# Output transposes moved to VectorE 32x32 blocks plus SBUF-to-SBUF DMA, gate broadcast in split float32r, and an adjusted DMA cost in the list scheduler

A Trainium2 kernel in Tile, reviewed for correctness before it was run.

## The reference

~~~python
import math
import jax, jax.numpy as jnp
from jax import lax
import numpy as np
D_MODEL = 1024
BATCH = 1
SEQ = 1024
DEPTH = 1
N_MIXERS = 2
NORM_EPS = 1e-6
GLA_HEADS = 4
GLA_DK = D_MODEL // 2
GLA_DV = D_MODEL
GLA_DK_HEAD = GLA_DK // GLA_HEADS
GLA_DV_HEAD = GLA_DV // GLA_HEADS
GLA_RANK = 16
GLA_TAU = 16.0
GLA_CHUNK = 64
GLA_IN = 2 * GLA_DK + GLA_DV + GLA_RANK + GLA_DV
DSW_HEADS = 16
DSW_HEAD_DIM = D_MODEL // DSW_HEADS
DSW_WIDTH = DSW_HEADS * DSW_HEAD_DIM
DSW_GROUPS = ((128, 1), (512, 4), (2048, 16))
N_GROUPS = len(DSW_GROUPS)
DSW_IN = N_GROUPS * 3 * DSW_WIDTH + DSW_WIDTH
REL_BUCKETS = 32
REL_MAX_DIST = 2048
kernel_name = "hybrid_gla_dilated_swa_adaln"
def rmsnorm(x, g):
    x32 = x.astype(jnp.float32)
    y = x32 * lax.rsqrt(jnp.mean(x32 * x32, axis=-1, keepdims=True) + NORM_EPS)
    return y.astype(x.dtype) * g
def t5_causal_bucket(n):
    max_exact = REL_BUCKETS // 2
    nf = np.maximum(n, 1).astype(np.float32)
    large = max_exact + (np.log(nf / max_exact) / math.log(REL_MAX_DIST / max_exact)
                         * (REL_BUCKETS - max_exact)).astype(np.int32)
    large = np.minimum(large, REL_BUCKETS - 1)
    return np.where(n < max_exact, n, large).astype(np.int32)
def gla_mixer(h, w_in, w_alpha, b_alpha, norm_g, w_out):
    B, S, _ = h.shape
    H, dk, dv, C = GLA_HEADS, GLA_DK_HEAD, GLA_DV_HEAD, GLA_CHUNK
    nc = S // C
    proj = h @ w_in
    q, k, v, g_lr, r = jnp.split(
        proj, [GLA_DK, 2 * GLA_DK, 2 * GLA_DK + GLA_DV, 2 * GLA_DK + GLA_DV + GLA_RANK], axis=-1)
    log_a = jax.nn.log_sigmoid((g_lr @ w_alpha + b_alpha).astype(jnp.float32)) / GLA_TAU
    def chunks(t, d):
        return t.astype(jnp.float32).reshape(B, nc, C, H, d).transpose(0, 3, 1, 2, 4)
    q = chunks(q, dk) * (dk ** -0.5)
    k = chunks(k, dk)
    v = chunks(v, dv)
    b = jnp.cumsum(chunks(log_a, dk), axis=3)
    mid = b[:, :, :, C // 2:C // 2 + 1]
    a_intra = jnp.einsum('bhnid,bhnjd->bhnij', q * jnp.exp(b - mid), k * jnp.exp(mid - b))
    causal = jnp.tril(jnp.ones((C, C), dtype=bool))
    a_intra = jnp.where(causal, a_intra, 0.0)
    o = jnp.einsum('bhnij,bhnje->bhnie', a_intra, v)
    b_last = b[:, :, :, -1:]
    kv = jnp.einsum('bhnjd,bhnje->bhnde', k * jnp.exp(b_last - b), v)
    decay = jnp.exp(b_last[:, :, :, 0])
    def step(state, inp):
        dec, kv_n = inp
        return dec[..., None] * state + kv_n, state
    _, states = lax.scan(step, jnp.zeros((B, H, dk, dv), jnp.float32),
                         (decay.transpose(2, 0, 1, 3), kv.transpose(2, 0, 1, 3, 4)))
    o = o + jnp.einsum('bhnid,nbhde->bhnie', q * jnp.exp(b), states)
    o = o.transpose(0, 2, 3, 1, 4).reshape(B, S, H, dv)
    o = rmsnorm(o, norm_g)
    o = o.reshape(B, S, GLA_DV).astype(h.dtype) * jax.nn.silu(r)
    return o @ w_out
def dilated_group_attn(q, k, v, rel_bias, window, dil):
    B, S, H, Dh = q.shape
    span = window // dil
    L = S // dil
    nb = -(-L // span)
    Lp = nb * span
    def to_sub(t):
        t = t.reshape(B, L, dil, H, Dh).transpose(0, 2, 3, 1, 4)
        return jnp.pad(t, ((0, 0), (0, 0), (0, 0), (0, Lp - L), (0, 0)))
    def banded(t):
        tp = jnp.pad(to_sub(t), ((0, 0), (0, 0), (0, 0), (span, 0), (0, 0)))
        prev = tp[:, :, :, :Lp].reshape(B, dil, H, nb, span, Dh)
        cur = tp[:, :, :, span:].reshape(B, dil, H, nb, span, Dh)
        return jnp.concatenate([prev, cur], axis=-2)
    qs = to_sub(q).reshape(B, dil, H, nb, span, Dh)
    kb, vb = banded(k), banded(v)
    qi = np.arange(span)[:, None]
    kj = np.arange(2 * span)[None, :]
    steps = qi + span - kj
    in_window = (steps >= 0) & (steps <= span)
    bucket = t5_causal_bucket(np.clip(steps, 0, span) * dil)
    bias = rel_bias[bucket].transpose(2, 0, 1).astype(jnp.float32)
    first_block = (np.arange(nb) == 0)[:, None, None]
    mask = in_window[None] & (~first_block | (kj >= span)[None])
    logits = jnp.einsum('bdhnqe,bdhnke->bdhnqk', qs, kb).astype(jnp.float32) * (Dh ** -0.5)
    logits = jnp.where(mask, logits + bias[:, None], -jnp.inf)
    lse = jax.nn.logsumexp(logits, axis=-1)
    p = jnp.exp(logits - lse[..., None])
    o = jnp.einsum('bdhnqk,bdhnke->bdhnqe', p.astype(vb.dtype), vb)
    o = o.reshape(B, dil, H, Lp, Dh)[:, :, :, :L].transpose(0, 3, 1, 2, 4).reshape(B, S, H, Dh)
    lse = lse.reshape(B, dil, H, Lp)[:, :, :, :L].transpose(0, 3, 1, 2).reshape(B, S, H)
    return o, lse
def dilated_mixer(h, w_in, w_out, rel_bias):
    B, S, _ = h.shape
    proj = h @ w_in
    qkv = proj[..., :N_GROUPS * 3 * DSW_WIDTH].reshape(B, S, N_GROUPS, 3, DSW_HEADS, DSW_HEAD_DIM)
    gate = proj[..., N_GROUPS * 3 * DSW_WIDTH:]
    outs, lses = [], []
    for g, (window, dil) in enumerate(DSW_GROUPS):
        o, lse = dilated_group_attn(qkv[:, :, g, 0], qkv[:, :, g, 1], qkv[:, :, g, 2],
                                    rel_bias, window, dil)
        outs.append(o)
        lses.append(lse)
    w = jax.nn.softmax(jnp.stack(lses, axis=0), axis=0)
    o = jnp.sum(w[..., None] * jnp.stack(outs, axis=0).astype(jnp.float32), axis=0)
    o = o.reshape(B, S, DSW_WIDTH).astype(h.dtype) * jax.nn.silu(gate)
    return o @ w_out
def setup_inputs(seed: int = 0) -> dict:
    key = jax.random.key(seed)
    ks = jax.random.split(key, 16)
    n_gla = (DEPTH + N_MIXERS - 1) // N_MIXERS
    n_dsw = DEPTH // N_MIXERS
    nrm = jax.random.normal
    f32 = jnp.float32
    return {
        "x": nrm(ks[0], (BATCH, SEQ, D_MODEL), f32),
        "c": nrm(ks[1], (BATCH, D_MODEL), f32),
        "ada_w": nrm(ks[2], (DEPTH, D_MODEL, 3 * D_MODEL), f32) * D_MODEL ** -0.5,
        "ada_b": nrm(ks[3], (DEPTH, 3 * D_MODEL), f32) * 0.02,
        "norm_g": 1.0 + 0.05 * nrm(ks[4], (DEPTH, D_MODEL), f32),
        "gla_w_in": nrm(ks[5], (n_gla, D_MODEL, GLA_IN), f32) * D_MODEL ** -0.5,
        "gla_w_alpha": nrm(ks[6], (n_gla, GLA_RANK, GLA_DK), f32) * GLA_RANK ** -0.5,
        "gla_b_alpha": nrm(ks[7], (n_gla, GLA_DK), f32) * 0.1,
        "gla_norm_g": 1.0 + 0.05 * nrm(ks[8], (n_gla, GLA_DV_HEAD), f32),
        "gla_w_out": nrm(ks[9], (n_gla, GLA_DV, D_MODEL), f32) * GLA_DV ** -0.5,
        "dsw_w_in": nrm(ks[10], (n_dsw, D_MODEL, DSW_IN), f32) * D_MODEL ** -0.5,
        "dsw_w_out": nrm(ks[11], (n_dsw, DSW_WIDTH, D_MODEL), f32) * DSW_WIDTH ** -0.5,
        "rel_bias": nrm(ks[12], (REL_BUCKETS, DSW_HEADS), f32) * 0.5,
        "final_g": 1.0 + 0.05 * nrm(ks[13], (D_MODEL,), f32),
    }
def reference(x, c, ada_w, ada_b, norm_g, gla_w_in, gla_w_alpha, gla_b_alpha, gla_norm_g,
              gla_w_out, dsw_w_in, dsw_w_out, rel_bias, final_g):
    c_act = jax.nn.silu(c)
    for i in range(DEPTH):
        mod = c_act @ ada_w[i] + ada_b[i]
        shift, scale, gate = jnp.split(mod, 3, axis=-1)
        h = rmsnorm(x, norm_g[i]) * (1.0 + scale[:, None]) + shift[:, None]
        j = i // N_MIXERS
        if i % N_MIXERS == 0:
            y = gla_mixer(h, gla_w_in[j], gla_w_alpha[j], gla_b_alpha[j], gla_norm_g[j], gla_w_out[j])
        else:
            y = dilated_mixer(h, dsw_w_in[j], dsw_w_out[j], rel_bias)
        x = x + gate[:, None] * y
    return rmsnorm(x, final_g)
_drawn_inputs = setup_inputs
def setup_inputs(seed=0):
    import zlib
    import numpy as np
    out = dict(_drawn_inputs(seed))
    spreads = {}
    factors = {}
    for name, (base, spread) in spreads.items():
        noise = np.random.default_rng([zlib.crc32(name.encode()), seed]).standard_normal(out[name].shape)
        drawn = base * np.exp(spread * noise) if base else spread * noise
        out[name] = __import__('jax').numpy.asarray(drawn.astype(out[name].dtype))
    for name, factor in factors.items():
        out[name] = (out[name] * factor).astype(out[name].dtype)
    return out
~~~

## The kernel before

This version passed the check below.

~~~python
import math
import concourse.bass as bass
import concourse.tile as tile
from concourse import mybir
from concourse._compat import with_exitstack
F32 = mybir.dt.float32
F32R = mybir.dt.float32r
U8 = mybir.dt.uint8
AF = mybir.ActivationFunctionType
ALU = mybir.AluOpType
D = 1024
NT = 8
NH = 4
EPS = 1e-6
QS = 128 ** -0.5
LAG = 4
WARM = (7, 17, 4, 3)
TICK = 3.4133
SILU = "silu_and_others"
LNEXP = "natural_log_exp_and_others"
class Program:
    LAT = {"pe": 0.19, "act": 0.15, "dve": 0.13, "pool": 0.12, "sync": 0.95, "dma": 0.95}
    P = {"off": 8.0, "pad": 3.0}
    def __init__(self, nc):
        self.eng = {"pe": nc.tensor, "act": nc.scalar, "dve": nc.vector, "pool": nc.gpsimd, "sync": nc.sync}
        self.ops, self.acc, self.prev, self.last, self.dead = [], {}, {}, {}, set()
        self.pe_time = 0.0
        self.first_loads = True
    def engine(self, name):
        return _Engine(self, name)
    def tile(self, pool, tag, shape, dt, name):
        t = pool.tile(shape, dt, name=name, tag=tag)
        k = t.tensor.name
        self.prev[k] = self.last.get((id(pool), tag))
        self.last[id(pool), tag] = k
        self.acc[k] = []
        return t
    def region(self, ap):
        k = ap.tensor.name
        if k not in self.acc:
            return None
        (ps, n), free = ap.ap[0], ap.ap[1:]
        cols = 1
        for st, m in reversed(free):
            if st:
                cols = (1 << m) - 1 if (st, cols) == (1, 1) else sum(cols << (st * i) for i in range(m))
        return k, ap.offset // ps, ap.offset // ps + n, cols << (ap.offset % ps)
    def cost(self, e, m, out, ins, kw):
        n = 1
        for d in out.shape[1:]:
            n *= d
        psum = any(a.space == bass.MemoryType.PSUM for a in ins + [out])
        if m == "dma_start":
            return n * out.shape[0] * 4 / 360e3
        if e == "pe":
            if m == "transpose":
                return 0.11
            k = 1 if ins[0].dtype == F32R else 4
            return 0.0135 + n * k / 2400 if n > 1 else 0.22
        if e == "act":
            return (0.05 if psum else 0.09) + n / 1200 + (0.2 if "accum_out" in kw else 0) + \
                (0.095 * sum(hasattr(kw.get(a, 0), "tensor") for a in ("scale", "bias")))
        if e == "dve":
            fast = m in ("tensor_copy", "tensor_scalar", "memset") and not psum
            return (0.13 if "scalar" in m else 0.068) + n * (0.52 if fast else 1.042) / 1000
        if m != "tensor_tensor":
            return 0.08 + n * 0.8 / 1000
        return 0.46 if kw.get("op") == ALU.pow else 0.11 + n * 2.1 / 1000
    def add(self, e, m, args, kw):
        aps = [a for a in list(args) + list(kw.values()) if hasattr(a, "tensor")]
        i = len(self.ops)
        out, ins = aps[0], aps[1:]
        op = dict(i=i, e=e, m=m, call=(args, kw), cost=self.cost(e, m, out, ins, kw), pred={}, held=set(), pos=self.pe_time, rank=None)
        big = [a for a in ins if a.space != bass.MemoryType.PSUM and len(a.shape) > 1 and a.shape[-1] > 1]
        fast = m in ("tensor_copy", "tensor_scalar") and out.space != bass.MemoryType.PSUM
        op["lock"] = bool(e == "pool" and big or e == "dve" and (len(big) > 1 or big and fast))
        if m == "dma_start" and self.first_loads:
            op["rank"] = i - 1e6
        wr = [out] + ([kw["accum_out"]] if "accum_out" in kw else [])
        rd = [a for a in ins if not any(a is w for w in wr)]
        for w, group in ((True, wr), (False, rd)):
            for ap in group:
                r = self.region(ap)
                if r is None:
                    continue
                k = r[0]
                for j, jw, q in self.acc[k]:
                    if j == i:
                        continue
                    bank = ap.space == bass.MemoryType.PSUM and self.ops[j]["e"] != e
                    hit = (w or jw) and q[1] < r[2] and r[1] < q[2] and q[3] & r[3]
                    if bank or hit:
                        op["pred"][j] = True
                assert k not in self.dead, (k, m)
                if self.prev[k]:
                    self.dead.add(self.prev[k])
                    for j, _, _ in self.acc[self.prev[k]]:
                        op["pred"][j] = True
                self.acc[k].append((i, w, r))
        if e == "pe":
            self.pe_time += op["cost"]
        self.ops.append(op)
        return i
    def hold(self, then, *firsts):
        for i in firsts:
            assert i < then
            self.ops[then]["held"].add(i)
            self.ops[then]["pred"].setdefault(i, True)
    def schedule(self):
        ops = self.ops
        succ = [[] for _ in ops]
        for o in ops:
            for j in o["pred"]:
                succ[j].append(o["i"])
        def lat(a, b):
            if a["m"] == "dma_start":
                return self.LAT["dma"]
            if a["e"] == b["e"] and a["i"] in b["held"]:
                return 0.0
            return 0.0 if a["e"] == "pe" and b["e"] == "pe" else self.LAT[a["e"]]
        for o in reversed(ops):
            lst = o["pos"] if o["e"] == "pe" else o["pos"] + self.P["off"]
            for j in succ[o["i"]]:
                lst = min(lst, ops[j]["lst"] - lat(o, ops[j]) - o["cost"])
            o["lst"], o["key"] = lst, lst if o["rank"] is None else o["rank"]
        left = [len(o["pred"]) for o in ops]
        ready = [0.0] * len(ops)
        avail = {e: [] for e in self.eng}
        free = {e: 0.7 for e in self.eng}
        free["pe"] = -9.0
        dma_free = ring = 0.0
        port = {"dve": 0.0, "pool": 0.0}
        done = [0.0] * 8
        cols, table = {}, SILU
        for o in ops:
            if not left[o["i"]]:
                avail[o["e"]].append(o["i"])
        order = []
        ranked = [o["i"] for o in ops if o["rank"] is not None and o["e"] == "sync"]
        ranked = [-1] + ranked[::-1]
        while True:
            best = None
            for e, a in avail.items():
                a = [i for i in a if e != "sync" or ops[i]["rank"] is None or i == ranked[-1]]
                if a:
                    t = max(free[e], min(ready[i] for i in a))
                    if best is None or t < best[0]:
                        best = (t, e, a)
            if best is None:
                break
            t, e, a = best
            i = min((i for i in a if ready[i] <= t), key=lambda i: (ops[i]["key"], i))
            avail[e].remove(i)
            if i == ranked[-1]:
                ranked.pop()
            o = ops[i]
            if o["m"] == "dma_start":
                t = max(t, done[-8])
                ring = max(ring, t) + 0.475
                free[e] = ring if e == "sync" else t + 0.06
                dma_free = end = max(dma_free, ring + 0.65) + o["cost"]
                done.append(end + self.LAT["dma"])
            else:
                c = o["cost"]
                if e == "pe":
                    tick = int(t / TICK)
                    cols[tick] = cols.get(tick, 0) + (c * 2400 if o["call"][0][0].shape[-1] > 1 else 0)
                    if cols.get(tick - 1, 0) < 3072 or tick < 4 and cols.get(tick - 2, 0) < 3072:
                        c *= 2
                if e == "act":
                    f = o["call"][0][2]
                    want = SILU if f == AF.Silu else LNEXP if f in (AF.Exp, AF.Ln) else table
                    o["load"] = want if want != table else None
                    c += 1.28 if want != table else 0
                    table = want
                if o["lock"]:
                    t = max(t, port["pool" if e == "dve" else "dve"])
                    port[e] = t + c
                free[e] = end = t + c
            o["t"] = t
            order.append(o)
            for j in succ[i]:
                ready[j] = max(ready[j], end + lat(o, ops[j]))
                left[j] -= 1
                if not left[j]:
                    avail[ops[j]["e"]].append(j)
        assert len(order) == len(ops)
        return order
    def issue(self):
        for o in self.schedule():
            if o.get("load"):
                self.eng["act"].preload_act_table_set(o["load"])
            getattr(self.eng[o["e"]], o["m"])(*o["call"][0], **o["call"][1])
class _Engine:
    def __init__(self, prog, name):
        self.prog, self.name = prog, name
    def __getattr__(self, m):
        return lambda *args, **kw: self.prog.add(self.name, m, args, kw)
@with_exitstack
def gla_block(ctx, tc, x, c, ada_w, ada_b, norm_g, w_in, w_alpha, b_alpha, gn_g, w_out, final_g, out):
    nc = tc.nc
    prog = Program(nc)
    pe, act, dve, pool, sync = (prog.engine(e) for e in ("pe", "act", "dve", "pool", "sync"))
    sb = ctx.enter_context(tc.tile_pool(name="sb", bufs=1))
    ps = ctx.enter_context(tc.tile_pool(name="ps", bufs=1, space=bass.MemoryType.PSUM))
    ctx.enter_context(tc.manual_schedule())
    cnt = [0]
    def T(tag, shape, dt=F32):
        cnt[0] += 1
        return prog.tile(sb, tag, shape, dt, f"{tag}_{cnt[0]}")
    def P(tag, shape=(128, 512)):
        cnt[0] += 1
        return prog.tile(ps, "p" + tag, list(shape), F32, f"p{tag}_{cnt[0]}")
    def f(ap):
        return ap.bitcast(F32)
    x, ada_w, ada_b, w_in, w_out = x[0], ada_w[0], ada_b[0], w_in[0], w_out[0]
    xt = x.rearrange("(t p) d -> t p d", p=128)
    ot = out[0].rearrange("(t p) d -> t p d", p=128)
    ada4 = ada_w.rearrange("(k p) (s c) -> p k s c", p=128, s=3)
    wink = w_in.rearrange("(k p) c -> k p c", p=128)
    winp = w_in.rearrange("(k p) c -> p k c", p=128)
    woutk = w_out.rearrange("(k p) c -> k p c", p=128)
    nc.scalar.preload_act_table_set(SILU)
    rows = T("rows", [32, 128])
    sync.dma_start(rows[0:8, :], c[0].rearrange("(a b) -> a b", b=128))
    act.dma_start(rows[8:16, :], norm_g[0].rearrange("(a b) -> a b", b=128))
    act.dma_start(rows[16:32, :], ada_b[0:2048].rearrange("(a b) -> a b", b=128))
    XS, ADA, WRAW = {}, {}, {}
    def load_x(t):
        XS[t] = T(f"x{t}" if t < 4 else f"qk{t - 4}0", [128, D])
        sync.dma_start(XS[t], xt[t])
    def load_ada(kt, j):
        a = T(("qk01", "qk11", "qk21", "qk31", "qk00", "qk10")[2 * (kt % 3) + j], [128, 4, 2, 128])
        ADA[kt, j] = a
        for s in range(2):
            sync.dma_start(a[:, :, s, :], ada4[:, 4 * j:4 * j + 4, s, kt * 128:(kt + 1) * 128])
    def load_w(kt):
        WRAW[kt] = T(f"raw{kt % 3}", [128, 2, 384])
        sync.dma_start(WRAW[kt], wink[kt, :, 0:1024].rearrange("p (i c) -> p i c", i=2)[:, :, 0:384])
    def load_w3(kt):
        WRAW[kt, 3] = T(f"raw{2 + kt % 2}", [128, 2, 128])
        sync.dma_start(WRAW[kt, 3], wink[kt, :, 0:1024].rearrange("p (i c) -> p i c", i=2)[:, :, 384:512])
    load_x(0)
    load_x(1)
    load_ada(0, 0)
    load_ada(0, 1)
    load_w(0)
    load_x(2)
    load_x(3)
    ident = T("ident", [128, 128])
    pool.memset(ident, 1.0)
    pool.affine_select(ident, ident, pattern=[[1, 128]], base=0, channel_multiplier=-1,
                       compare_op=ALU.is_equal, fill=0.0)
    ones = T("ones", [128, 128])
    dve.memset(ones, 1.0)
    mh = T("mh", [128, 4])
    dve.memset(mh, -0.5)
    cols = T("cols", [128, 32])
    cact = T("cact", [128, 8])
    bsc1 = T("bsc1", [128, 8])
    scol = T("scol", [128, 8])
    tcol = T("tcol", [128, 8])
    ss = T("ss", [128, 8])
    rst = T("rst", [128, 8])
    def small_cols():
        ptr = P("tr")
        pe.transpose(ptr[:, 0:32], rows, ident[:32, :32])
        dve.tensor_copy(cols, ptr[:, 0:32])
        act.activation(cact, cols[:, 0:8], AF.Silu)
        dve.tensor_scalar(bsc1, cols[:, 24:32], 1.0, None, op0=ALU.add)
    rows2 = T("D3", [6, 128])
    cols2 = T("cols2", [128, 6])
    gcol = cols2[:, 0:2]
    bcol = cols2[:, 2:6]
    def small_cols2():
        ptr = P("md")
        pe.transpose(ptr[:, 0:6], rows2, ident[:6, :6])
        dve.tensor_copy(cols2, ptr[:, 0:6])
    def rms_sq(t):
        jk = T("hl7" if t < 4 else "G", [128, D])
        return act.activation(jk, XS[t], AF.Square, accum_out=ss[:, t:t + 1])
    def rms_rs(t):
        u = ss[:, t:t + 1]
        (pool if t < 4 else dve).tensor_scalar(u, u, 1.0 / D, EPS, op0=ALU.mult, op1=ALU.add)
        pool.tensor_tensor(rst[:, t:t + 1], u, mh[:, 0:1], op=ALU.pow)
    def rms_sc(t, c0=0, c1=D, eng="dve"):
        o, r = XS[t][:, c0:c1], rst[:, t:t + 1]
        if eng == "dve":
            return dve.tensor_scalar(o, o, r, None, op0=ALU.mult)
        return act.activation(o, o, AF.Copy, scale=r)
    ACC = {}
    KV = {1: 5}
    def mod_acc(kt, j):
        sums = []
        if j == 0:
            ACC[kt] = [T(n, [128, 256]) for n in (("Sf0", "rs"), ("Sf1", "v4"))[kt % 2]]
        for kk in range(4 * j, min(4 * j + 4, KV.get(kt, 8))):
            a = ADA[kt, j][:, kk % 4].rearrange("p s c -> p (s c)")
            acc = ACC[kt][kk % 2]
            if kk < 2 and kt in (1, 2):
                dve.tensor_scalar(acc, a, cact[:, kk:kk + 1], None, op0=ALU.mult)
            elif kk < 2:
                act.activation(acc, a, AF.Copy, scale=cact[:, kk:kk + 1])
            else:
                sums.append(dve.scalar_tensor_tensor(acc, a, cact[:, kk:kk + 1], acc, op0=ALU.mult, op1=ALU.add))
        if j == 1:
            dve.tensor_tensor(ACC[kt][0], ACC[kt][0], ACC[kt][1], op=ALU.add)
        return sums
    def mod_mm(kt):
        pm = P("md")
        k0 = KV.get(kt, 8)
        for kk in range(k0, 8):
            for s in range(2):
                pe.matmul(pm[:, s:s + 1], ADA[kt, 1][:, kk % 4, s, :], cact[:, kk:kk + 1],
                          start=kk == k0 and s == 0, stop=False)
        for s in range(2):
            last = pe.matmul(pm[:, s:s + 1], ACC[kt][0][:, 128 * s:128 * s + 128], ones[:, 0:1],
                             start=k0 == 8 and s == 0, stop=s == 1)
        shift = dve.tensor_tensor(tcol[:, kt:kt + 1], pm[:, 0:1], cols[:, 16 + kt:17 + kt], op=ALU.add)
        return last, shift, dve.scalar_tensor_tensor(scol[:, kt:kt + 1], pm[:, 1:2], bsc1[:, kt:kt + 1],
                                               cols[:, 8 + kt:9 + kt], op0=ALU.add, op1=ALU.mult)
    HH, HL, HT = {}, {}, {}
    HP = {}
    def h_tr(kt, half, bank, part=(0, 4)):
        p = HP[kt, half, part[0]] = HP[kt, half, 0] if part[0] else P(bank)
        for i in range(*part):
            pe.transpose(p[:, i * 128:(i + 1) * 128], XS[4 * half + i][:, kt * 128:(kt + 1) * 128], ident)
    def h_hi(kt, half, part=(0, 4)):
        if half == part[0] == 0:
            HH[kt] = T(f"hh{kt}", [128, D], F32R)
            HL[kt] = T(f"hl{kt}", [128, D], F32R)
        sc, sh = scol[:, kt:kt + 1], tcol[:, kt:kt + 1]
        c0, c1 = 128 * part[0], 128 * part[1]
        p = HP[kt, half, part[0]][:, c0:c1]
        t = HP[kt, half, part[0], "t"] = T(f"Shl{(kt + part[0] // 2) % 2}", [128, 512])[:, c0:c1]
        first = act.activation(HH[kt][:, 512 * half + c0:512 * half + c1], p, AF.Identity, scale=sc, bias=sh)
        HT[kt] = act.activation(t, p, AF.Identity, scale=sc, bias=sh)
        return first, HT[kt]
    def h_lo(kt, half, part=(0, 4)):
        hs = slice(512 * half + 128 * part[0], 512 * half + 128 * part[1])
        dve.tensor_tensor(HL[kt][:, hs], HP[kt, half, part[0], "t"], f(HH[kt][:, hs]), op=ALU.subtract)
    def h_tile(kt, half, bank):
        h_tr(kt, half, bank)
        h_hi(kt, half)
        h_lo(kt, half)
    WH, WL = {}, {}
    def w_split(kt, c0=0, c1=384):
        if c0 == 0:
            WH[kt] = T(f"wa{2 * kt}", [128, D], F32R)
            WL[kt] = T(f"wa{2 * kt + 1}", [128, D], F32R)
        raw = WRAW[kt] if c0 == 0 else WRAW[kt, 3]
        hi, lo = (w[kt].rearrange("p (i c) -> p i c", i=2)[:, :, c0:c1] for w in (WH, WL))
        i = act.activation(hi, raw, AF.Copy)
        if c0 == 0 and kt > 1:
            prog.hold(i, HT[kt - 1])
        return dve.tensor_tensor(lo, raw, f(hi), op=ALU.subtract)
    PAIRS = ((0, 0), (0, 1), (1, 0))
    def proj_pass(p, kt, half, m, j):
        hs = slice(512 * half, 512 * half + 512)
        w = (WH, WL, WH)[j][kt]
        h = (HH, HH, HL)[j][kt]
        pe.matmul(p, w[:, m * 128:(m + 1) * 128], h[:, hs],
                  start=(kt == 0 and j == 0), stop=(kt == 7 and j == 2))
    QK = {}
    def evac_qk(p, m, half, eng):
        h, isk = m % 4, m // 4
        if (h, half) not in QK:
            QK[h, half] = T(f"qk{h}{1 - half}", [128, 2, 512])
        dst = QK[h, half][:, isk, :]
        if eng == "a":
            act.activation(dst, p, AF.Copy, scale=1.0 if isk else QS)
        elif isk:
            dve.tensor_copy(dst, p)
        else:
            dve.tensor_scalar(dst, p, QS, None, op0=ALU.mult)
    WA = T("WA", [128, 512], F32R)
    gw = T("ATf0", [128, 8, 16])
    W = {}
    def gate_w_load():
        war = W["a"] = T("x1", [128, 512])
        sync.dma_start(rows2[0:2, :], gn_g[0].rearrange("(a b) -> a b", b=128))
        sync.dma_start(rows2[2:6, :], b_alpha[0].rearrange("(a b) -> a b", b=128))
        pool.memset(war, 0.0)
        sync.dma_start(gw, winp[:, :, 2048:2064])
        for q0 in (0, 32, 96):
            sync.dma_start(war[q0:q0 + 16, :], w_alpha[0])
    def gate_w_conv():
        war = W["a"]
        act.activation(WA, war, AF.Copy)
        dve.tensor_tensor(WA[32:64, :], war[32:64, :], f(WA[32:64, :]), op=ALU.subtract)
    def keep_warm(n, bank="m5", after=()):
        warm = P(bank)
        for _ in range(n):
            prog.hold(pe.matmul(warm[:, 0:128], ones, ones, start=True, stop=True), *after)
    LO, HI = (0, 2), (2, 4)
    keep_warm(WARM[0])
    rms_sq(0)
    small_cols()
    keep_warm(WARM[1])
    rms_rs(0)
    rms_sc(0)
    rms_sq(1)
    rms_rs(1)
    rms_sc(1, 0, 128)
    mod_acc(0, 0)
    mod_acc(0, 1)
    rms_sc(1, 128, D, "act")
    last, *done = mod_mm(0)
    keep_warm(WARM[2], "m5", [last])
    h_tr(0, 0, "tr", LO)
    prog.hold(w_split(0), *done)
    first, then = h_hi(0, 0, LO)
    h_lo(0, 0, LO)
    prog.hold(then, first)
    for t in (2, 3):
        prog.hold(rms_sq(t), then)
        rms_rs(t)
        rms_sc(t, 0, 128, "act")
    h_tr(0, 0, "tr", HI)
    first, then = h_hi(0, 0, HI)
    h_lo(0, 0, HI)
    prog.hold(then, first)
    load_ada(1, 0)
    load_ada(1, 1)
    load_w(1)
    mod_acc(1, 0)
    for t in (2, 3):
        prog.hold(rms_sc(t, 128, 256, "act"), first)
    mod_acc(1, 1)
    M6 = [0, 4, 1, 5, 2, 6]
    mp = {m: P(f"m{i}") for i, m in enumerate(M6)}
    for kt in range(8):
        prog.pe_time += prog.P["pad"]
        if kt < 6:
            load_ada(kt + 2, 0)
            load_ada(kt + 2, 1)
            load_w(kt + 2)
        if kt == 0:
            for half in range(2):
                if half:
                    keep_warm(WARM[3], "md", [last])
                    _, *done = mod_mm(1)
                    h_tr(1, 0, "tr")
                    lo = w_split(1)
                    prog.hold(lo, *done)
                    first, then = h_hi(1, 0)
                    h_lo(1, 0)
                    for t in (2, 3):
                        prog.hold(rms_sc(t, 256, D, "act"), then)
                    for i in mod_acc(2, 0):
                        prog.hold(i, lo)
                    mod_acc(2, 1)
                hs = slice(256 * half, 256 * half + 256)
                for j in range(3):
                    for m in M6:
                        last = pe.matmul(mp[m][:, hs], (WH, WL, WH)[j][0][:, m * 128:(m + 1) * 128],
                                         (HH, HH, HL)[j][0][:, hs], start=half == j == 0, stop=False)
                prog.pe_time += 2.0
        for j in range(3):
            for m in M6:
                if kt > 0:
                    proj_pass(mp[m], kt, 0, m, j)
            if 0 < kt < 7 and j == 0:
                mod_mm(kt + 1)
                h_tr(kt + 1, 0, "tr")
                w_split(kt + 1)
                h_hi(kt + 1, 0)
                h_lo(kt + 1, 0)
                if kt < 6:
                    mod_acc(kt + 2, 0)
                    mod_acc(kt + 2, 1)
    for t in range(4, 8):
        load_x(t)
    for kt in range(8):
        load_w3(kt)
        w_split(kt, 384, 512)
    gate_w_load()
    small_cols2()
    gate_w_conv()
    prog.first_loads = False
    for i, m in enumerate(M6):
        evac_qk(mp[m], m, 0, "ad"[i % 2])
    for t in range(4, 8):
        rms_sq(t)
        rms_rs(t)
        rms_sc(t)
    G = T("G", [128, D], F32R)
    GT = [T(f"gt{i}", [128, 128]) for i in range(2)]
    for i in range(2):
        pool.memset(GT[i], 0.0)
    def g_evac(t, p):
        dve.tensor_copy(GT[t % 2].rearrange("p (q c) -> p q c", c=32)[:, :, 0:16],
                        p.rearrange("p (o c) -> p o c", o=1).to_broadcast([128, 4, 16]))
    def g_tr(j):
        p = P("tr")
        for i in range(2):
            pe.transpose(p[:, 128 * i:128 * i + 128], GT[i], ident)
        g = G[:, 256 * j:256 * j + 256]
        act.activation(g, p[:, 0:256], AF.Copy)
        dve.tensor_tensor(g[96:128, :], p[96:128, 0:256], f(g[96:128, :]), op=ALU.subtract)
    for i, m in enumerate((3, 7)):
        p = P(f"m{i}")
        for kt in range(8):
            for j in range(3):
                proj_pass(p, kt, 0, m, j)
            if 8 * i + kt >= 5 and kt % 2 == 1:
                k1 = (8 * i + kt - 5) // 2
                h_tile(k1, 1, ("tr", "m4")[k1 % 2])
        evac_qk(p, m, 0, "ad"[i])
    h_tile(6, 1, "tr")
    h_tile(7, 1, "m4")
    RING = ["x0", "x1", "x2", "x3", "wa0", "wa1", "wa2", "wa3"]
    WP, WPR, WG = {}, {}, {}
    def load_piece(b, kt, slot=None):
        if slot is None:
            r = T(f"raw{kt % 4}", [128, 512])
        else:
            if kt % 2 == 0:
                WPR[slot] = T(slot, [128, 2, 512])
            r = WPR[slot][:, kt % 2, :]
        WPR[b, kt] = r
        if b < 4:
            sync.dma_start(r[:, 0:256], wink[kt, :, 1024 + 256 * b:1280 + 256 * b])
            sync.dma_start(r[:, 256:512], wink[kt, :, 2064 + 256 * b:2320 + 256 * b])
        else:
            sync.dma_start(r, woutk[kt, :, 512 * (b - 4):512 * (b - 4) + 512])
    def scale_piece(b, kt):
        r = WPR[b, kt]
        dve.scalar_tensor_tensor(r, r, gcol[:, kt % 2:kt % 2 + 1],
                                 GB[:, 512 * (b - 4):512 * (b - 4) + 512], op0=ALU.mult, op1=ALU.mult)
    def conv_piece(b, kt):
        w = T(RING[kt], [128, 2, 512 if b else 528], F32R)
        if b == 0:
            act.activation(w[:, 0, 0:16], gw[:, kt, :], AF.Copy)
            dve.tensor_tensor(w[:, 1, 0:16], gw[:, kt, :], f(w[:, 0, 0:16]), op=ALU.subtract)
            WG[kt] = w
            w = w[:, :, 16:528]
        WP[b, kt] = w
        r = WPR[b, kt]
        act.activation(w[:, 0, :], r, AF.Copy)
        eng = pool if kt in (2, 4, 6) else dve
        eng.tensor_tensor(w[:, 1, :], r, f(w[:, 0, :]), op=ALU.subtract)
    p3, p7 = P("m2"), P("m3")
    for kt in range(8):
        for j in range(3):
            proj_pass(p3, kt, 1, 3, j)
            proj_pass(p7, kt, 1, 7, j)
    evac_qk(p3, 3, 1, "a")
    evac_qk(p7, 7, 1, "d")
    for kt in range(4):
        load_piece(0, kt)
    for kt in range(4):
        conv_piece(0, kt)
        load_piece(0, kt + 4)
    mp = {m: P(b) for b, m in zip(("m0", "m1", "m4", "m5", "tr", "md"), M6)}
    for kt in range(8):
        for j in range(3):
            for m in M6:
                proj_pass(mp[m], kt, 1, m, j)
        if kt in (1, 2):
            conv_piece(0, 2 * kt + 2)
            conv_piece(0, 2 * kt + 3)
    for i, m in enumerate(M6):
        evac_qk(mp[m], m, 1, "ad"[i % 2])
    rs = T("rs", [128, 256])
    pool.memset(rs, 1.0)
    for s in range(2):
        pool.memset(rs[:, 128 * s:128 * s + 1], 0.0)
    mask = T("mask", [128, 128], U8)
    mf = T("D3", [128, 128])
    pool.memset(mf, 1.0)
    pool.affine_select(mf, mf, pattern=[[1, 128]], base=0, channel_multiplier=-1,
                       compare_op=ALU.is_ge, fill=0.0)
    dve.tensor_copy(mask, mf)
    ATF = [T(f"ATf{i}", [128, 128]) for i in range(2)]
    for i in range(2):
        pool.memset(ATF[i], 0.0)
    ET = T("wa14", [128, 4, 256])
    KT = T("wa15", [128, 2, 2, 256], F32R)
    XF = T("wa7", [128, D])
    XH = [T(f"wa{8 + i}", [128, D], F32R) for i in range(2)]
    XL = [T(f"wa{10 + i}", [128, D], F32R) for i in range(2)]
    VT = [T(f"wa{4 + i}", [128, 2, 2, 256], F32R) for i in range(2)]
    VT = [VT[i // 2][:, i % 2] for i in range(4)] + [T("v4", [128, 2, 256], F32R)]
    SF = [T(f"Sf{i}", [128, 256]) for i in range(2)]
    dec = T("dec", [128, 32])
    oss = T("oss", [128, 32])
    ors = T("ors", [128, 32])
    OG, X, SHL, KD = {}, {}, {}, {}
    def c4(ap):
        return ap.rearrange("p (c i) -> p c i", i=64)
    def e_head(u):
        h, half, o = u // 4, (u % 4) // 2, 256 * (u % 2)
        pz = P("tr")
        ts = slice(256 * (u % 4), 256 * (u % 4) + 256)
        pe.matmul(pz[:, :256], WA[:, 128 * h:128 * h + 128], G[:, ts], start=True, stop=True)
        t1, t2 = ET[:, 0, :], ET[:, 1, :]
        dve.tensor_scalar(t2, pz[:, :256], bcol[:, h:h + 1], 0.0, op0=ALU.add, op1=ALU.min)
        act.activation(t1, pz[:, :256], AF.Abs, bias=bcol[:, h:h + 1])
        act.activation(t1, t1, AF.Exp, scale=-1.0)
        act.activation(t1, t1, AF.Ln, bias=1.0)
    def e_scan(u):
        t1, t2, B, D1 = (ET[:, i, :] for i in range(4))
        dve.tensor_tensor(t2, t2, t1, op=ALU.subtract)
        dve.tensor_tensor_scan(B, rs, t2, 0.0, op0=ALU.mult, op1=ALU.add)
        B4 = c4(B)
        dve.tensor_tensor(c4(D1), B4, B4[:, :, 32:33].to_broadcast([128, 4, 64]), op=ALU.subtract)
        Xf = XF
        Q = Xf[:, 0:384].rearrange("p (s i) -> p s i", s=2)
        B2 = B.rearrange("p (s i) -> p s i", s=2)
        dve.tensor_tensor(Q[:, :, 64:128], B2[:, :, 64:128], B2[:, :, 32:33].to_broadcast([128, 2, 64]),
                          op=ALU.subtract)
        kd = T("D3", [128, 256])
        KD[u] = kd
        pool.tensor_tensor(kd.rearrange("p (s i) -> p s i", s=2),
                           B2[:, :, 127:128].to_broadcast([128, 2, 128]), B2, op=ALU.subtract)
    def e_exp(u):
        B, D1 = ET[:, 2, :], ET[:, 3, :]
        Xf, kd = XF, KD[u]
        Q = Xf[:, 0:384].rearrange("p (s i) -> p s i", s=2)
        q4 = Xf[:, 0:384].rearrange("p (s a i) -> p s a i", s=2, a=3)
        B2 = B.rearrange("p (s i) -> p s i", s=2)
        act.activation(Xf[:, 640:896], B, AF.Exp, scale=1 / 16)
        act.activation(q4[:, :, 0:3:2, :], D1.rearrange("p (s a i) -> p s a i", s=2, a=2), AF.Exp, scale=1 / 16)
        act.activation(Q[:, :, 64:128], Q[:, :, 64:128], AF.Exp, scale=1 / 16)
        act.activation(Xf[:, 384:640], D1, AF.Exp, scale=-1 / 16)
        act.activation(kd, kd, AF.Exp, scale=1 / 16)
        act.activation(dec[:, 2 * u:2 * u + 2], B2[:, :, 127], AF.Exp, scale=1 / 16)
    def e_mul(u):
        h, half, o = u // 4, (u % 4) // 2, 256 * (u % 2)
        q = QK[h, half][:, 0, o:o + 256]
        k = QK[h, half][:, 1, o:o + 256]
        Xf, kd = XF, KD[u]
        Q = Xf[:, 0:384].rearrange("p (s i) -> p s i", s=2)
        q2 = q.rearrange("p (s i) -> p s i", s=2)
        dve.tensor_tensor(kd, kd, k, op=ALU.mult)
        dve.tensor_tensor(Xf[:, 640:896], Xf[:, 640:896], q, op=ALU.mult)
        dve.tensor_tensor(Q[:, :, 0:128], Q[:, :, 0:128], q2, op=ALU.mult)
        dve.tensor_tensor(Q[:, :, 128:192], Q[:, :, 128:192], q2[:, :, 64:128], op=ALU.mult)
        dve.tensor_tensor(Xf[:, 384:640], Xf[:, 384:640], k, op=ALU.mult)
    def e_split(u):
        xh, xl = XH[u % 2][:, 0:896], XL[u % 2][:, 0:896]
        act.activation(xh, XF[:, 0:896], AF.Copy)
        pool.tensor_tensor(xl, XF[:, 0:896], f(xh), op=ALU.subtract)
        X[u] = (xh, xl)
    def e_kt(u):
        p = P("md" if u > 2 else "tr")
        for s in range(2):
            pe.transpose(p[:, 128 * s:128 * s + 128], KD[u][:, 128 * s:128 * s + 128], ident)
        kt = KT[:, u % 2]
        act.activation(kt[:, 0, :], p[:, :256], AF.Copy)
        dve.tensor_tensor(kt[:, 1, :], p[:, :256], f(kt[:, 0, :]), op=ALU.subtract)
    def mm3(p, a, b, first=True, last=True):
        for j, (i0, i1) in enumerate(PAIRS):
            pe.matmul(p, a[i0], b[i1], start=first and j == 0, stop=last and j == 2)
    ATH, PO = {}, {}
    def gla_at(n):
        u, s = n // 2, n % 2
        p = P("m0")
        mm3(p[:, 0:192], [a[:, 384 + 128 * s:512 + 128 * s] for a in X[u]],
            [a[:, 192 * s:192 * s + 192] for a in X[u]])
        at = ATF[n % 2]
        dve.copy_predicated(at[0:64, :], mask[0:64, :], p[0:64, 0:128])
        dve.copy_predicated(at[64:128, 64:128], mask[64:128, 64:128], p[64:128, 128:192])
        ah, al = XH[n % 2][:, 896:1024], XL[n % 2][:, 896:1024]
        ATH[n] = (ah, al)
        dve.tensor_copy(ah, at)
        dve.tensor_tensor(al, at, f(ah), op=ALU.subtract)
    def vt(n):
        v = VT[n % 5]
        return [v[:, 0, :], v[:, 1, :]]
    def gla_kv(n):
        if n % 8 == 7:
            return
        u, s = n // 2, n % 2
        p = P("m1")
        kt = KT[:, u % 2]
        mm3(p[:, :256], [kt[:, i, 128 * s:128 * s + 128] for i in range(2)], vt(n))
        sf, so = SF[(n + 1) % 2], SF[n % 2]
        if n % 8 == 0:
            dve.tensor_copy(sf, p[:, :256])
        else:
            dve.scalar_tensor_tensor(sf, so, dec[:, n:n + 1], p[:, :256], op0=ALU.mult, op1=ALU.add)
        sh = T(f"Shl{n % 2}", [128, 2, 256], F32R)
        SHL[n + 1] = sh
        act.activation(sh[:, 0, :], sf, AF.Copy)
        pool.tensor_tensor(sh[:, 1, :], sf, f(sh[:, 0, :]), op=ALU.subtract)
    def gla_o(n):
        u, s = n // 2, n % 2
        p = P(("m4", "m5")[n % 2 if n > 2 else 0])
        PO[n] = p
        inter = n % 8 != 0
        if inter:
            mm3(p[:, :256], [X[u][i][:, 640 + 128 * s:768 + 128 * s] for i in range(2)],
                [SHL[n][:, i, :] for i in range(2)], last=False)
        mm3(p[:, :256], ATH[n], vt(n), first=not inter)
        act.activation(p[:, 256:512], p[:, :256], AF.Square, accum_out=oss[:, n:n + 1])
        dve.tensor_scalar(oss[:, n:n + 1], oss[:, n:n + 1], 1.0 / 256, EPS, op0=ALU.mult, op1=ALU.add)
        pool.tensor_tensor(ors[:, n:n + 1], oss[:, n:n + 1], mh[:, 0:1], op=ALU.pow)
    def gla_og(n):
        og = OG[n // 4][:, n % 4, :]
        dve.scalar_tensor_tensor(og, PO[n][:, :256], ors[:, n:n + 1], og, op0=ALU.mult, op1=ALU.mult)
    def og_tag(b):
        return f"wa{12 + b}" if b < 2 else f"qk{b // 2 - 1}{1 - b % 2}"
    VB = ["m2", "m3"]
    def vr_evac(n, p, pr=None):
        if n % 4 == 0:
            OG[n // 4] = T(og_tag(n // 4), [128, 4, 256])
        v = VT[n % 5]
        pr = p[:, 256:512] if pr is None else pr
        act.activation(v[:, 0, :], p[:, 0:256], AF.Copy)
        dve.tensor_tensor(v[:, 1, :], p[:, 0:256], f(v[:, 0, :]), op=ALU.subtract)
        act.activation(OG[n // 4][:, n % 4, :], pr, AF.Copy)
    def silu(b):
        o = OG[b].rearrange("p a e -> p (a e)")
        act.activation(o, o, AF.Silu)
    GB = T("wg", [128, D])
    GA = {}
    def gate_init():
        pool.memset(GB, 0.0)
        sync.dma_start(GB[0:1, :], ada_b[2048:3072].rearrange("(o d) -> o d", o=1))
    def gate_load(i):
        GA[i] = T(f"raw{i % 4}", [128, 512])
        kk, j = i // 2, i % 2
        sync.dma_start(GA[i], ada_w[kk * 128:(kk + 1) * 128, 2048 + 512 * j:2560 + 512 * j])
    def gate_acc(i):
        kk, j = i // 2, i % 2
        g = GB[:, 512 * j:512 * j + 512]
        dve.scalar_tensor_tensor(g, GA[i], cact[:, kk:kk + 1], g, op0=ALU.mult, op1=ALU.add)
    def gate_bc(i):
        p = P("tr")
        pe.matmul(p, ones, GB[:, 512 * i:512 * i + 512], start=True, stop=True)
        dve.tensor_copy(GB[:, 512 * i:512 * i + 512], p)
    OT = {}
    def o_tr(t):
        oh = T(f"hh{t}", [128, 8, 128], F32R)
        ol = T(f"hl{t}", [128, 8, 128], F32R)
        OT[t] = (oh, ol)
        for g in range(2):
            p = P(("tr", "md")[g])
            for i in range(4):
                e = 4 * g + i
                src = OG[(e // 2) * 2 + t // 4][:, t % 4, 128 * (e % 2):128 * (e % 2) + 128]
                pe.transpose(p[:, 128 * i:128 * i + 128], src, ident)
            hi = oh[:, 4 * g:4 * g + 4, :].rearrange("p a b -> p (a b)")
            lo = ol[:, 4 * g:4 * g + 4, :].rearrange("p a b -> p (a b)")
            act.activation(hi, p, AF.Copy)
            dve.tensor_tensor(lo, p, f(hi), op=ALU.subtract)
    XRT = ["qk31", "G", "qk30", "wa7", "wa4", "wa5", "wa14", "wa8"]
    XR, FS = {}, {}
    def load_xr(t):
        XR[t] = T(XRT[t], [128, D])
        sync.dma_start(XR[t], xt[t])
    def hooks(s):
        H = {}
        def at(k, fn, *a):
            H.setdefault(k, []).append((fn, a))
        n = s - LAG
        u = (s - 2) // 2
        b, t = s // 8, s % 8
        if t == 0 and 1 <= b < 6:
            for k in (6, 7):
                at(k - 6, conv_piece, b, k)
        if s % 4 == 1 and 5 <= s <= 33:
            at(4 if s < 33 else 0, silu, s // 4 - 1)
        if 0 <= u < 16:
            d = 0 if u > 3 else 2
            if s % 2 == 0:
                if d:
                    at(0, g_tr, u)
                at(d, e_head, u)
                at(3 + d // 2, e_scan, u)
                at(4 + d // 2, e_exp, u)
                at(6 + d // 2, e_mul, u)
            else:
                at(d // 2, e_split, u)
                at(3 + d // 2, e_kt, u)
        if 0 <= n - 1 < 32:
            at(0, gla_o, n - 1)
            at(6, gla_og, n - 1)
        if 0 <= n < 32:
            at(2, gla_at, n)
            at(5, gla_kv, n)
        if b < 5:
            x45, x67 = (f"qk{b}1", "wa6") if b < 4 else ("wa10", "wa11")
            if t == (2 if b >= 3 else 5):
                for k in range(4):
                    at(5, load_piece, b + 1, k)
            if (b, t) == (4, 4) or b < 4 and t == (2 if b == 3 else 5):
                for k in (6, 7):
                    at(5 if b < 4 else 0, load_piece, b + 1, k, x67)
            if t == 6:
                for k in (4, 5):
                    at(0, load_piece, b + 1, k, x45)
            if t == 7:
                for k in range(6):
                    at(k + 2, conv_piece, b + 1, k)
            if b >= 3:
                if 3 <= t < 6:
                    at(2, scale_piece, b + 1, (0, 2, 6)[t - 3])
                    at(5, scale_piece, b + 1, (1, 3, 7)[t - 3])
                if t == 6:
                    at(5, scale_piece, b + 1, 4)
                if t == 7:
                    at(0, scale_piece, b + 1, 5)
        if s < 5:
            for i in range(4):
                if s > 0:
                    at(i, gate_acc, 4 * (s - 1) + i)
                if s < 4:
                    at(4, gate_load, 4 * s + i)
            if s == 0:
                at(0, gate_init)
        if s == 5:
            at(0, gate_bc, 0)
        if s == 7:
            at(0, gate_bc, 1)
        if s >= 31 and s < 39:
            at(4 if s == 31 else 1, o_tr, s - 31)
        if s >= 32 and s < 40:
            at(4, load_xr, s - 32)
        return H
    def run_hooks(H, k):
        for fn, a in H.get(k, ()):
            fn(*a)
    for s in range(32):
        H = hooks(s)
        t = s % 8
        p = P(VB[s % 2])
        if s < 8:
            pr = P(("m5", "md")[s % 2])
            groups = [(p[:, 0:272], 0, 272), (pr[:, 0:256], 272, 528)]
        else:
            groups = [(p, 0, 512)]
        for kt in range(8):
            w = WP[s // 8, kt] if s >= 8 else WG[kt]
            for o, c0, c1 in groups:
                for j, (hi, wi) in enumerate(PAIRS):
                    h = (HH, HL)[hi][kt]
                    pe.matmul(o, h[:, 128 * t:128 * t + 128], w[:, wi, c0:c1],
                              start=(kt == 0 and j == 0), stop=(kt == 7 and j == 2))
            run_hooks(H, kt)
        if s < 8:
            g_evac(s, p[:, 0:16])
            vr_evac(s, p[:, 16:272], pr[:, 0:256])
        else:
            vr_evac(s, p)
    fg = None
    for s in range(32, 48):
        H = hooks(s)
        a, t = (s - 32) // 8, s % 8
        if a == 0:
            FS[t] = T(f"fs{t}", [128, 4])
        fss = FS[t]
        def finish(p, c0, c1, i):
            dve.tensor_tensor(xr[:, c0:c1], p, xr[:, c0:c1], op=ALU.add)
            act.activation(p, xr[:, c0:c1], AF.Square, accum_out=fss[:, i:i + 1])
        parts = [(0, 512)] if s < 47 else [(0, 256), (256, 512)]
        for i, (c0, c1) in enumerate(parts):
            p = P(VB[s % 2] if s < 47 else ("m0", "m1")[i])[:, 0:c1 - c0]
            for kt in range(8):
                w = WP[4 + a, kt]
                mm_o = OT[t]
                for j, (oi, wi) in enumerate(PAIRS):
                    pe.matmul(p, mm_o[oi][:, kt, :], w[:, wi, c0:c1],
                              start=(kt == 0 and j == 0), stop=(kt == 7 and j == 2))
                run_hooks(H, kt)
            xr = XR[t]
            finish(p, 512 * a + c0, 512 * a + c1, a + i)
            if a == 0:
                dve.tensor_scalar(fss[:, 0:1], fss[:, 0:1], D * EPS, None, op0=ALU.add)
            else:
                dve.tensor_tensor(fss[:, 0:1], fss[:, 0:1], fss[:, a + i:a + i + 1], op=ALU.add)
                if s == 47:
                    cs = slice(0 if i == 0 else 512 + c0, 512 + c1)
                    dve.tensor_tensor(xr[:, cs], xr[:, cs], fg[:, cs], op=ALU.mult)
        if s == 36:
            fg = T("wa9", [128, D])
            sync.dma_start(fg, bass.AP(tensor=final_g.tensor, offset=final_g.offset, ap=[[0, 128], [1, D]]))
            dve.tensor_scalar(fg, fg, D ** 0.5, None, op0=ALU.mult)
        if a == 1:
            r = fss[:, 3:4]
            pool.tensor_tensor(r, fss[:, 0:1], mh[:, 0:1], op=ALU.pow)
            if s < 47:
                dve.scalar_tensor_tensor(xr, xr, r, fg, op0=ALU.mult, op1=ALU.mult)
                sync.dma_start(ot[t], xr)
            else:
                dve.tensor_scalar(xr[:, 0:640], xr[:, 0:640], r, None, op0=ALU.mult)
                sync.dma_start(ot[t][:, 0:640], xr[:, 0:640])
                act.activation(xr[:, 640:D], xr[:, 640:D], AF.Copy, scale=r)
                sync.dma_start(ot[t][:, 640:D], xr[:, 640:D])
    prog.issue()
_INS = ["x", "c", "ada_w", "ada_b", "norm_g", "gla_w_in", "gla_w_alpha", "gla_b_alpha", "gla_norm_g",
        "gla_w_out", "final_g"]
def kernel(**inputs):
    import numpy as np
    import concourse.bacc as bacc
    from concourse.bass_utils import run_bass_kernel_spmd as run
    nc = bacc.Bacc("TRN2", target_bir_lowering=False, num_devices=1, dynamic_dma_scratch_size=4096)
    arrays, args = {}, []
    for n in _INS:
        a = np.ascontiguousarray(inputs[n])
        arrays["in_" + n] = a
        args.append(nc.dram_tensor("in_" + n, a.shape, mybir.dt.from_np(a.dtype), kind="ExternalInput").ap())
    o = nc.dram_tensor("out_0", (1, 1024, 1024), F32, kind="ExternalOutput").ap()
    with tile.TileContext(nc) as tc:
        gla_block(tc, *args, o)
    r = run(nc, [arrays], core_ids=[0])
    return r.results[0]["out_0"]
~~~

## The change

The change takes work off TensorE. For the first three heads, the gated output is transposed in 32x32 blocks on VectorE, and sixteen small DMAs per output group put the blocks in place. Only the last head still goes through PE transposes in `o_tr`. The gate broadcast becomes two float32r matmuls on a hi/lo split of `GB` instead of one fp32 matmul, and the scheduler charges DMAs that read SBUF at a lower bandwidth.

~~~diff
--- before.py
+++ after.py
@@ -50,9 +50,9 @@
         for d in out.shape[1:]:
             n *= d
         psum = any(a.space == bass.MemoryType.PSUM for a in ins + [out])
         if m == "dma_start":
-            return n * out.shape[0] * 4 / 360e3
+            return n * out.shape[0] * 4 / (76e3 if ins[0].tensor.name in self.acc else 360e3)
         if e == "pe":
             if m == "transpose":
                 return 0.11
             k = 1 if ins[0].dtype == F32R else 4
@@ -383,9 +383,11 @@
         pool.memset(war, 0.0)
         sync.dma_start(gw, winp[:, :, 2048:2064])
         for q0 in (0, 32, 96):
             sync.dma_start(war[q0:q0 + 16, :], w_alpha[0])
+    onesr = T("onesr", [128, 128], F32R)
     def gate_w_conv():
+        dve.tensor_copy(onesr, ones)
         war = W["a"]
         act.activation(WA, war, AF.Copy)
         dve.tensor_tensor(WA[32:64, :], war[32:64, :], f(WA[32:64, :]), op=ALU.subtract)
     def keep_warm(n, bank="m5", after=()):
@@ -726,27 +728,45 @@
     def gate_acc(i):
         kk, j = i // 2, i % 2
         g = GB[:, 512 * j:512 * j + 512]
         dve.scalar_tensor_tensor(g, GA[i], cact[:, kk:kk + 1], g, op0=ALU.mult, op1=ALU.add)
+    GS = {}
+    def gate_split(i):
+        if i == 0:
+            GS[0] = T("wa6", [128, 2, 512], F32R)
+        g = GB[:, 512 * i:512 * i + 512]
+        act.activation(GS[0][:, 0, :], g, AF.Copy)
+        pool.tensor_tensor(GS[0][:, 1, :], g, f(GS[0][:, 0, :]), op=ALU.subtract)
     def gate_bc(i):
         p = P("tr")
-        pe.matmul(p, ones, GB[:, 512 * i:512 * i + 512], start=True, stop=True)
+        for j in range(2):
+            pe.matmul(p, onesr, GS[0][:, j, :], start=j == 0, stop=j == 1)
         dve.tensor_copy(GB[:, 512 * i:512 * i + 512], p)
     OT = {}
+    def o_blocks(b):
+        y = T("oy", [128, 4, 8, 32])
+        for i in range(4):
+            dve.transpose(y[:, i].rearrange("p e i -> p (e i)"), OG[b][:, i, :])
+        O2[b] = T(og_tag(b), [128, 4, 2, 128])
+        yv = y.rearrange("p t (g c) i -> p t g c i", c=4)
+        for c in range(4):
+            for r in range(4):
+                sync.dma_start(O2[b][32 * c:32 * c + 32, :, :, 32 * r:32 * r + 32],
+                               yv[32 * r:32 * r + 32, :, :, c, :])
+    O2 = {}
     def o_tr(t):
         oh = T(f"hh{t}", [128, 8, 128], F32R)
         ol = T(f"hl{t}", [128, 8, 128], F32R)
         OT[t] = (oh, ol)
-        for g in range(2):
-            p = P(("tr", "md")[g])
-            for i in range(4):
-                e = 4 * g + i
-                src = OG[(e // 2) * 2 + t // 4][:, t % 4, 128 * (e % 2):128 * (e % 2) + 128]
-                pe.transpose(p[:, 128 * i:128 * i + 128], src, ident)
-            hi = oh[:, 4 * g:4 * g + 4, :].rearrange("p a b -> p (a b)")
-            lo = ol[:, 4 * g:4 * g + 4, :].rearrange("p a b -> p (a b)")
-            act.activation(hi, p, AF.Copy)
-            dve.tensor_tensor(lo, p, f(hi), op=ALU.subtract)
+        p = P(("tr", "md")[t % 2])
+        for i in range(2):
+            pe.transpose(p[:, 128 * i:128 * i + 128], OG[6 + t // 4][:, t % 4, 128 * i:128 * i + 128], ident)
+        for g in range(4):
+            hi = oh[:, 2 * g:2 * g + 2, :].rearrange("p a b -> p (a b)")
+            lo = ol[:, 2 * g:2 * g + 2, :].rearrange("p a b -> p (a b)")
+            src = O2[2 * g + t // 4][:, t % 4].rearrange("p a b -> p (a b)") if g < 3 else p[:, 0:256]
+            act.activation(hi, src, AF.Copy)
+            dve.tensor_tensor(lo, src, f(hi), op=ALU.subtract)
     XRT = ["qk31", "G", "qk30", "wa7", "wa4", "wa5", "wa14", "wa8"]
     XR, FS = {}, {}
     def load_xr(t):
         XR[t] = T(XRT[t], [128, D])
@@ -810,12 +830,16 @@
                 if s < 4:
                     at(4, gate_load, 4 * s + i)
             if s == 0:
                 at(0, gate_init)
+        if s == 4:
+            at(4, gate_split, 0)
         if s == 5:
             at(0, gate_bc, 0)
-        if s == 7:
-            at(0, gate_bc, 1)
+            at(0, gate_split, 1)
+            at(4, gate_bc, 1)
+        if s % 4 == 0 and 8 <= s <= 28:
+            at(7, o_blocks, s // 4 - 2)
         if s >= 31 and s < 39:
             at(4 if s == 31 else 1, o_tr, s - 31)
         if s >= 32 and s < 40:
             at(4, load_xr, s - 32)
~~~

## The check

The check is the build for the chip, then a run in the instruction-level simulator with its race detector on. The run must end, and the outputs must be finite and agree with the reference within bounds. The ways it can end:

A. it passes
B. a data race: two accesses to the same memory (SBUF, PSUM or DRAM) that nothing orders, a PSUM bank conflict among them
C. a semaphore race: a wait that different increments can meet, or an increment or clear that is not ordered with a wait and can change what the wait sees
D. deadlock or hang: instructions wait on each other for ever, whether the build finds the cycle, the simulator stops, or the run times out
E. NaN or inf turns up in an output or on the way
F. wrong values: finite, but they differ from the reference by more than the check allows
G. a read of memory that was never written or still holds another tile's data, or an access out of bounds
H. the build refuses the kernel: no space, an operand or instruction that the hardware rules do not allow, or a check of the builder such as low-precision accumulation
I. the chip stops the program with an error

## The review, before the run

**Transposed layout (the main risk).** `OG[b][:, i, :]` holds 128 tokens by 256 head dims. After `dve.transpose`, `y[32r+a, t, e, i]` is token `32r+i`, dim `32e+a`. This uses the Trainium skill's VectorE page, which says 32x32 blocks are transposed independently.

With `e = 4g+c`, the target is `O2[32c+a, t, g, 32r+i]`. The DMA writes `O2[b][32c:32c+32, :, :, 32r:32r+32]` from `yv[32r:32r+32, :, :, c, :]`, and both sides are [32, 4, 2, 32]. The indices agree, and the 16 (c, r) pairs cover every byte of `O2`.

`o_tr` puts head `g` into `oh[:, 2g:2g+2, :]`, the same e = 2·head + half numbering as before. Head 3 uses `OG[6 + t // 4]` through `p[:, 0:256]`, which two PE transposes fill.

**When o_blocks runs.** `gla_og(4b+3)` is at s = 4b+8, hook 6. `o_blocks(b)` is at s = 4b+8, hook 7, for s = 8..28, so b = 0..5. That is exactly what `g < 3` reads. `silu(b)` runs at s = 4b+5, earlier. No later code reads `OG[0..5]`, so `assert k not in self.dead` holds.

**Slot reuse.**
- `O2[b]` takes `og_tag(b)` after `OG[b]`. Its DMAs get all of `OG[b]`'s accesses as predecessors through `self.prev`.
- The piece loads on qk01, qk11 and qk21 come before the `OG` tiles of those tags. No later tile takes wa12, wa13, qk01, qk00, qk11 or qk10.
- `oy` has one slot. The next block's transposes depend on the previous sixteen DMAs.

**wa6 for `GS`.** The last `gate_acc` is at s=4, hook 3, and `gate_split(0)` is at s=4, hook 4. `gate_bc(0)` then `gate_split(1)` run at s=5, hook 0, in that list order. `gate_bc(1)` is at s=5, hook 4. `load_piece(1, 6, "wa6")` is at s=5, hook 5, so the new wa6 tile starts after the last `GS` access. The earlier owner, `WH[3]`, is finished before the main loop.

**PSUM.** `gate_bc(1)` and `e_kt(1)` both use "tr" at s=5, hook 4, one after the other, and each tile is confined to its function. `o_tr` now uses one of "tr" or "md" per tile. Its ScalarE read and VectorE read are ordered by `hi`. `start=j == 0, stop=j == 1` is a proper group.

**float32r.** `onesr` is written by `dve.tensor_copy` into an F32R tile in `gate_w_conv`, well before use. 1.0 is exact, and hi + lo keeps nearly all the fp32 bits. Pool already writes F32R outputs elsewhere.

**SBUF space.** Adding up the tags by maximum size gives about 217.7 KB per partition before. `onesr` adds 512 B and `oy` adds 4096 B, for about 222.3 KB. The skill's SBUF page gives 224 KiB active. Taking the `dynamic_dma_scratch_size=4096` carveout as per-partition bytes leaves 225,280 B. It is tight, but fits even with small tiles padded to 128 B.

**Scheduler.** `ins[0].tensor.name in self.acc` only changes a cost. The order remains topological over `pred`, so a new order cannot break a dependency recorded there or create a cycle among them. The new DMAs have `rank` None, so they do not block the ranked loads.

**Instruction legality.** The transposes are [128, 256] fp32, SBUF to SBUF, with both dims multiples of 32. The DMA patterns have four dims, while the ADA loads are split per `s` into three. Here strides 256 and 128 with count 2 merge on both sides into [128, 8], leaving three dims. The two SBUF inputs of each new `lo` subtraction start at partition 0.

**Least trust.** The pair `dve.transpose` and the sixteen-way `sync.dma_start` in `o_blocks`: they are new instruction forms here, and their acceptance by the builder is not shown by older code. The next doubt is the roughly 3 KB of SBUF slack.

A 0.83, B 0.02, C 0.01, D 0.02, E 0.01, F 0.03, G 0.02, H 0.05, I 0.01

Forecast: A

## The result

The version passed the check. It also gave the right result on a Trainium2 chip.

## Which parts matter

Each of these was run through the same check:

- the change without its part at lines 54 to 54 (from `return n * out.shape[0] * 4 / 360e3`) of the kernel before: passed the check

## Why

**Block transpose and reassembly.** The riskiest piece is `o_blocks`, because it computes layout by hand. `OG[b][:, i, :]` has tokens on partitions and 256 head dims along the row. The VectorE transpose works in 32x32 blocks, so `y[32r+a, t, e, i]` is token 32r+i, dim 32e+a. With e = 4g+c, the copy from `yv[32 * r:32 * r + 32, :, :, c, :]` into `O2[b][32 * c:32 * c + 32, :, :, 32 * r:32 * r + 32]` puts dim 128g+32c+a on partition 32c+a of half g, and token 32r+i in column 32r+i. The sixteen (c, r) pairs cover every byte of `O2[b]`. Exchanging `c` and `r` on one side only would give finite wrong values with no shape error, since both sides would still be 32 partitions by 4 by 2 by 32.

**When the blocks are read.** `gla_og(n)` is appended at trip s = n+5, hook 6. For n = 4b+3 that is s = 4b+8, and `at(7, o_blocks, s // 4 - 2)` places `o_blocks(b)` at the next hook of the same trip. At hook 5 it would have transposed a last slice that still held only the SiLU gate. The later `gla_og` would then have touched an `OG` tile whose slot `O2[b]` had taken, and `assert k not in self.dead` would have stopped the build.

**Slots.** `O2[b]` reuses `og_tag(b)`. Each of its sixteen DMAs takes every access of `OG[b]` as a predecessor through `self.prev`, and the sixteen write disjoint regions. `oy` has one slot, so the next `o_blocks` waits for all accesses of the previous `y`. For heads 0 to 2, `o_tr` reads `O2[2 * g + t // 4]`. Head 3 still reads `OG[6 + t // 4]`, which `o_blocks` never touches because s stops at 28.

**`GS` in "wa6".** `gate_bc(1)` moved from s = 7 to s = 5, hook 4. That matters: `load_piece(1, 6, "wa6")` comes at s = 5, hook 5, and takes the slot. With the call left at s = 7, the read of `GS[0]` would have hit the same assert. Within hook 0 of s = 5 the list order is `gate_bc(0)`, then `gate_split(1)`, so the first half is read before it is overwritten.

**Numerics.** `onesr` holds exactly 1.0, so its low part is zero and two products, ones·hi and ones·lo, stand for the fp32 product up to the rounding of the low part. The three-term `PAIRS` pattern is not needed. Leaving out the `lo` matmul would have dropped everything below float32r precision from the gate. How far that would move the output is not run.

**Space.** Summing the tags at their largest size gives about 222.2 kB per partition after `oy` (4096 B) and `onesr` (512 B). The limit is about 225.3 kB if the 4096-byte scratch is counted per partition. The build accepted it. A double-buffered `oy` would not have fitted by this count.

**Scheduler.** The new cost term also reprices the stores of `xr` to the output, since `xr` is a tracked tile. It enters only the times used to pick among ready operations. The order is built by counting `pred` down, so it stays consistent with every dependency recorded there whatever the costs are. The run without line 54's change also passed, so correctness does not rest on that number.

**Not settled.** No run left out `o_blocks`, the gate split or the hook moves separately. The slips above are argued from the code and not run. Nothing printed says how the tile framework turns these accesses into waits under `manual_schedule`; the passing race detector is the evidence that it does. Whether the change is faster is not shown.

## On a chip

The result states that this version was also right on a Trainium2 chip, which covers what the simulator leaves open about the VectorE transpose, the small SBUF-to-SBUF DMAs and the float32r products for that run. The Trainium skill's page on DMA says that the full completion-semaphore increment is what shows that a DMA's data has landed, and one good run does not prove every timing. Whether 76e3 describes the real copy rate rests on nothing shown.

## The review in hindsight

The forecast was right. The deciding step was the index derivation, "the target is `O2[32c+a, t, g, 32r+i]`", joined with the hook arithmetic that places `o_blocks(b)` one hook after `gla_og(4b+3)`. The `GS` lifetime was also closed properly: "`load_piece(1, 6, "wa6")` is at s=5, hook 5, so the new wa6 tile starts after the last `GS` access."

The scheduler argument, that a cost change cannot break a recorded dependency, is consistent with the run without line 54's part. The review did not note that the new cost also applies to the final output stores; that has no bearing on correctness.

The space count was close and reached the right side of the limit, but it assumed that the scratch is counted per partition. The two operations it trusted least, the VectorE transpose and the sixteen DMAs, were accepted.

## What to carry to other kernels

When a full transpose is rebuilt from block transposes plus copies, write out one element's partition and column before and after each step, and check that the copies cover the whole destination. When a buffer borrows another tag's slot, find the next tile of that tag in emission order and confirm that every access to the borrower comes before it, and that the previous owner's last access comes before the borrower's first. In a list scheduler, separate what feeds the dependency set from what feeds only the cost: a change to the cost cannot remove an edge, but it can reorder ready work and so expose an edge that was never recorded.
